# A change to a kernel

A Trainium2 kernel in raw Bass. Each change is traced through the code before it is run; then its result is given, and at the end why.

## The inputs

From the reference program:

~~~python
D_MODEL = 1024
BATCH = 1
SEQ = 512
DEPTH = 1
DEC_BATCH = 1
DEC_SEQ = 32
PAST_LEN = 128
CHUNK = 64
WINDOW = 128
WIN_CHUNKS = WINDOW // CHUNK
BAND = (WIN_CHUNKS + 1) * CHUNK
D_MIX = D_MODEL
HEAD_DIM = 64
N_HEADS = 8
N_KV_HEADS = 2
GQA_GROUP = N_HEADS // N_KV_HEADS
D_ATTN = N_HEADS * HEAD_DIM
D_KV = N_KV_HEADS * HEAD_DIM
D_CONV = D_MIX - D_ATTN
CONV_WIDTH = 3
D_FF = 2816
D_PLE = 256
RMS_EPS = 1e-6
ATTN_SCALE = HEAD_DIM ** -0.5
Q_END = D_ATTN
K_END = Q_END + D_KV
V_END = K_END + D_KV
B_END = V_END + D_CONV
C_END = B_END + D_CONV
D_IN = C_END + D_CONV
kernel_name = 'hymba_swa_sink_shortconv_macaron_ple_step'
_drawn_inputs = setup_inputs
def setup_inputs(seed: int = 0) -> dict:
    key = jax.random.key(seed)
    ks = iter(jax.random.split(key, 40))
    nrm = lambda shape, scale=1.0: jax.random.normal(next(ks), shape, jnp.float32) * scale
    gain = lambda dim: 1.0 + nrm((DEPTH, dim), 0.01)
    return {
        'x_prompt': nrm((BATCH, SEQ, D_MODEL)),
        'x_sample': nrm((DEC_BATCH, DEC_SEQ, D_MODEL)),
        'cache_attn_k': nrm((DEPTH, DEC_BATCH, WINDOW, N_KV_HEADS, HEAD_DIM)),
        'cache_attn_v': nrm((DEPTH, DEC_BATCH, WINDOW, N_KV_HEADS, HEAD_DIM)),
        'cache_conv': nrm((DEPTH, DEC_BATCH, CONV_WIDTH - 1, D_CONV)),
        'p_prompt': nrm((DEPTH, BATCH, SEQ, D_PLE)),
        'p_sample': nrm((DEPTH, DEC_BATCH, DEC_SEQ, D_PLE)),
        'norm_ffn1_pre': gain(D_MODEL),
        'w_ffn1_gate_up': nrm((DEPTH, D_MODEL, 2 * D_FF), D_MODEL ** -0.5),
        'w_ffn1_down': nrm((DEPTH, D_FF, D_MODEL), D_FF ** -0.5),
        'norm_ffn1_post': gain(D_MODEL),
        'norm_mix_pre': gain(D_MODEL),
        'w_in': nrm((DEPTH, D_MODEL, D_IN), D_MODEL ** -0.5),
        'conv_w': nrm((DEPTH, CONV_WIDTH, D_CONV), CONV_WIDTH ** -0.5),
        'attn_sinks': nrm((DEPTH, N_HEADS), 0.5),
        'norm_attn_out': gain(D_ATTN),
        'norm_conv_out': gain(D_CONV),
        'w_out': nrm((DEPTH, D_MIX, D_MODEL), D_MIX ** -0.5),
        'norm_mix_post': gain(D_MODEL),
        'norm_ffn2_pre': gain(D_MODEL),
        'w_ffn2_gate_up': nrm((DEPTH, D_MODEL, 2 * D_FF), D_MODEL ** -0.5),
        'w_ffn2_down': nrm((DEPTH, D_FF, D_MODEL), D_FF ** -0.5),
        'norm_ffn2_post': gain(D_MODEL),
        'norm_ple_pre': gain(D_MODEL),
        'w_ple_gate': nrm((DEPTH, D_MODEL, D_MODEL), D_MODEL ** -0.5),
        'w_ple_proj': nrm((DEPTH, D_PLE, D_MODEL), D_PLE ** -0.5),
        'norm_ple_post': gain(D_MODEL),
    }
def setup_inputs(seed=0):
    import zlib
    import numpy as np
    out = dict(_drawn_inputs(seed))
    spreads = {}
    factors = {'norm_ffn1_pre': 5.996,
     'norm_ffn1_post': 8.0,
     'norm_mix_pre': 3.765,
     'attn_sinks': 64.0,
     'norm_attn_out': 198.06,
     'norm_conv_out': 198.196,
     'norm_mix_post': 46.658,
     'norm_ffn2_pre': 197.291,
     'norm_ffn2_post': 200.0,
     'norm_ple_pre': 171.639,
     'norm_ple_post': 200.0,
     'cache_conv': 4.669}
    for name, (base, spread) in spreads.items():
        noise = np.random.default_rng([zlib.crc32(name.encode()), seed]).standard_normal(out[name].shape)
        drawn = base * np.exp(spread * noise) if base else spread * noise
        out[name] = __import__('jax').numpy.asarray(drawn.astype(out[name].dtype))
    for name, factor in factors.items():
        out[name] = (out[name] * factor).astype(out[name].dtype)
    return out
~~~

## The kernel

This version passes the check below. Parts that the changes do not touch are left out, as marked.

~~~python
from contextlib import ExitStack
import concourse.bass as bass
from concourse import mybir
F32 = mybir.dt.float32
F32R = mybir.dt.float32r
ALU = mybir.AluOpType
ACT = mybir.ActivationFunctionType
AX_X = mybir.AxisListType.X
P = 128
SLOTS = 4
MAXK = 11
A, B = 0, 1
def encoder_layer(nc, t):
# ... lines 14 to 19 left out
    KF = FF // P
# ... lines 21 to 34 left out
    NCL = 5
    NJ = KF - NCL
    STAGES = [("up1", 2 * KF, 4 * NCL, KD), ("down1", 0, 2 * KD, 0), ("mix", len(MIX), 2 * len(MIX), KD),
              ("out", KD, 2 * KD, KD), ("up2", 2 * KF, 4 * NCL, KD), ("down2", 0, 2 * KD, 0),
              ("ple", KD, 4 * KD, KD + KP)]
    C0, U0, stage_of, width_of, loads_of = {}, {}, [], [], []
    chunks = units = 0
    for name, n, un, kt in STAGES:
        C0[name], U0[name] = chunks, units
        chunks, units = chunks + n, units + un
        stage_of += [name] * n
        width_of += [kt] * n
        loads_of += [{"out": 3, "ple": 2}.get(name, 2 if name == "mix" and MIX[j][0] == "q" else 1)
                     for j in range(n)]
    NCHUNK = chunks
# ... lines 50 to 55 stand in the diff
    def job_of(c):
        j = c - C0[stage_of[c]]
        return j // 2 - NCL if stage_of[c][:2] == "up" and j >= 2 * NCL else None
    split_no = []
    for c in range(NCHUNK):
        split_no.append((split_no[-1] if c else 0) + (job_of(c) is None))
    HK, CT, NP = KD, KF - 2 * KD, KD // 2
    WIDE = [(p, i) for p in (1, 2, 6, 7, 5, 4, 3) for i in range(NP)]
    PLAIN = [("even", i, h) for g in (0, 2) for h in (A, B) for i in (g, g + 1)] + \
            [("odd", i, h) for h in (A, B) for i in range(NP)]
    WEIGHTS_OF = [(p, i) for p in (1, 2, "even", 6, 7, 5, 4, "odd", 3) for i in range(NP)]
    NRING = 7 * NP
    QSUMS = [("s0", 0), ("x", 0), ("s0", 1), ("x", 1), ("s3", 0), ("s3", 1), ("s0", 2), ("x", 2), ("s3", 2),
             ("s0", 3), ("x", 3), ("s3", 3)] + [("s1", i) for i in range(NP)]
    TORDER = (1, 2, 6, 7, 5, 4, 3)
    PAIRS = [(i, h) for g in range(0, NCL, 2) for h in (0, 1) for i in range(g, min(g + 2, NCL))]
    SEVEN = [(j - late, p) for j in range(NJ)
             for p, late in ((1, 0), (2, 0), (3, 1), (6, 0), (4, 1), (7, 0), (5, 0)) if j >= late][:-2] + \
            [(NJ - 1, p) for p in (5, 7, 3, 4)]
    def nth(j, p):
        return SEVEN.index((j, p)) + 1
    def wide(p, i):
        return len(SEVEN) + WIDE.index((p, i)) + 1
    def plain(s, kind, i, h):
        return U0[s] + PLAIN.index((kind, i, h)) + 1
# ... lines 81 to 96 left out
    FFN = {"up1": 0, "down1": 0, "up2": 1, "down2": 1}
    SQ0 = {"start": 0, "down1": 16, "mix": 48, "out": 64, "down2": 96, "ple": 128}
    Y0 = {"down1": 0, "out": 2 * KD, "down2": 4 * KD}
    PAIR0 = {"up1": 0, "up2": 2 * NCL, "ple": 4 * NCL}
    AFTER_DOWN = {"mix": "down1", "ple": "down2"}
    SUM0 = {"start": 0, "down1": 2, "mix": 6, "out": 10, "down2": 14, "ple": 18}
# ... lines 103 to 109 left out
    with ctx:
        def sb(name, shape, dt=F32):
            return ctx.enter_context(nc.sbuf_tensor(name, shape, dt))
        def sem(name):
            return ctx.enter_context(nc.semaphore(name))
        def at(offset, *shapes):
            with ExitStack() as o:
                if offset:
                    o.enter_context(nc.sbuf_tensor(f"before_{shapes[0][0]}", [P, offset // 4], F32))
                tiles = [o.enter_context(nc.sbuf_tensor(n, s, d)) for n, s, d in shapes]
            return tiles if len(tiles) > 1 else tiles[0]
# ... lines 121 to 132 left out
        RAW, WEIGHTS = 0, SLOTS * MAXK * P * 4
        X_LO = WEIGHTS + 2 * SLOTS * MAXK * P * 4
        X_HI_B = X_LO + KD * TILE
# ... lines 136 to 138 left out
        BLK = 4 * P
        JOB = 2 * 7 * BLK * 4
        raw = at(RAW, ("raw", [P, SLOTS, MAXK, P], F32))
        w_split = at(WEIGHTS, ("w_split", [P, SLOTS, 2, MAXK, P], F32R))
        x_lo = at(X_LO, ("x_lo", [P, KD, T], F32R))
        x_hi_b = at(X_HI_B, ("x_hi_b", [P, 2, T], F32R))
        x_hi_a = at(X_HI_A, ("x_hi_a", [P, KD - 2, T], F32R))
# ... lines 146 to 161 stand in the diff
        odd_last_raw = at(UPPER + 14 * TILE, ("odd_last_raw", [P, 2, CT, P], F32))
        odd_last_lo = at(UPPER + 14 * TILE, ("odd_last_lo", [P, 2, CT, P], F32R))
        last_hi = at(UPPER + 18 * TILE, ("last_hi", [P, 2, HK, P], F32R))
        th0, th1 = at(UPPER, ("th0", [P, HK, HT], F32R)), at(UPPER + 8 * TILE, ("th1", [P, HK, HT], F32R))
        ts2, ts2_lo = at(UPPER + 4 * TILE, ("ts2", [P, HK, HT], F32)), at(UPPER + 4 * TILE, ("ts2_lo", [P, HK, HT], F32R))
        ts3, ts3_lo = at(UPPER + 14 * TILE, ("ts3", [P, HK, HT], F32)), at(UPPER + 14 * TILE, ("ts3_lo", [P, HK, HT], F32R))
        ts4, ts4_lo = at(UPPER + 18 * TILE, ("ts4", [P, HK, HT], F32)), at(UPPER + 18 * TILE, ("ts4_lo", [P, HK, HT], F32R))
# ... lines 169 to 175 left out
        raw_up, s31 = at(RAW, ("raw_up", [P, SLOTS, KD, P], F32), ("s31", [P, 2, BLK], F32))
        x12 = at(RAW + SLOTS * KD * P * 4, ("x12", [P, 4, HT], F32))
        w_up, s24_first = at(WEIGHTS, ("w_up", [P, 3, 2, KD, P], F32R), ("s24_first", [P, 2, BLK], F32))
        odd_blocks, even_blocks, kept, s24_rest = at(
            WEIGHTS, ("odd_blocks", [P, 2, 7, BLK], F32R), ("even_blocks", [P, 2, 7, BLK], F32R),
            ("kept", [P, 4, HT], F32), ("s24_rest", [P, 2, BLK], F32))
        w_up3 = at(WEIGHTS + 2 * JOB, ("w_up3", [P, 2, KD, P], F32R))
# ... lines 183 to 188 left out
        m_lo = at(X_LO, ("m_lo", [P, KD, T], F32R))
# ... lines 190 to 217 left out
        def chunk_raw(c):
            return (raw_up if stage_of[c][:2] == "up" else raw)[:, slot_of[c], 0:width_of[c], :]
        EARLY = range(C0["up2"], C0["up2"] + 3)
        def chunk_part(c, part):
            if stage_of[c][:2] != "up":
                return w_split[:, slot_of[c], part, 0:width_of[c], :]
# ... lines 224 to 227 left out
            return w_up3[:, part] if slot_of[c] == 3 else w_up[:, slot_of[c], part]
# ... lines 229 to 235 left out
        def job_raw(s, j):
            slot = slot_of[C0[s] + 2 * (NCL + j)]
# ... lines 238 to 253 left out
        p2_bank = misc[:, 3, 0:HT]
        def first_bank(i):
            return bank[:, i, 0:HT]
        def other_bank(i):
            return misc[:, i, 0:HT]
# ... lines 259 to 265 stand in the diff
            return (sum_first_lo if lo else sum_first, narrow(h_lo if lo else h_raw, 0),
                    narrow(h_lo if lo else h_raw, 1), sum_last_lo if lo else sum_last)[i][:]
        def weights_at(b, lo):
            kind, i = b
            if kind == "even":
                return narrow(h_lo if lo else h_raw, i)[:, 0:CT] if i < 2 else (even_lo if lo else even_raw)[:, i - 2]
            if kind == "odd":
# ... lines 273 to 275 left out
            return quad(quads_lo if lo else quads, {1: 0, 2: 1, 7: 0, 5: 2, 4: 3, 3: 1}[kind], i)
        def weights_hi(b):
            kind, i = b
            if kind == "odd":
                return odd_lo[:, i, 1] if i < 3 else odd_last_lo[:, 1]
            if kind == 3:
                return h_lo[:, 0:HK, HT + i * P:HT + (i + 1) * P] if i < 2 else last_hi[:, i - 2]
            place = ring[:, WEIGHTS_OF.index(b) % 3]
            return place[:, 0:CT] if kind == "even" else place
        def h_quad(h, q):
            return h[:, q // 2 * HK:(q // 2 + 1) * HK, q % 2 * HT:(q % 2 + 1) * HT]
# ... lines 287 to 294 left out
        def y_down(m, h):
            i = m // 2
            if h == A:
                return h_raw[:, HK + i, 0:HT] if m % 2 else y_even_a[:, i, :]
            return y_odd_b[:, i, :] if m % 2 else h_raw[:, HK + NP + i, 0:HT]
        def y_mix(m, h):
            return y_out[:, m, h * HT:(h + 1) * HT]
        w_loaded = [sem(f"w_loaded{s}") for s in range(SLOTS)]
        hi_made, lo_made = sem("hi_made"), sem("lo_made")
        unit_done = sem("unit_done")
# ... lines 305 to 318 left out
        block_lo_made = [sem("block_lo_made1"), sem("block_lo_made2")]
        product_done = [sem("product_done1"), sem("product_done2")]
        p1_kept, u2_kept, u4_kept = ([sem(f"{n}{i}") for i in (1, 2)] for n in ("p1_kept", "u2_kept", "u4_kept"))
        gate_a_made, gate_a_act, gate_b_act = ([sem(f"{n}{i}") for i in (1, 2)]
# ... lines 323 to 329 stand in the diff
        p1_copied, u2_copied, u4_copied, even_b_copied = sem("p1_copied"), sem("u2_copied"), sem("u4_copied"), sem("even_b_copied")
        c22_made, y_ready = sem("c22_made"), sem("y_ready")
        z_ready, z_part, conv_step = sem("z_ready"), sem("z_part"), sem("conv_step")
        rows_made, padded, sinks_made = sem("rows_made"), sem("padded"), sem("sinks_made")
# ... lines 334 to 372 left out
        up = {s: t[w][0].rearrange("(k p) (h f c) -> h f p k c", p=P, h=2, c=P)
              for s, w in (("up1", "w_ffn1_gate_up"), ("up2", "w_ffn2_gate_up"))}
        w_down = {s: t[w][0].rearrange("(k p) (m c) -> m p k c", p=P, c=P)
# ... lines 376 to 378 left out
        def chunk_loads(c):
            s, j, slot = stage_of[c], c - C0[stage_of[c]], raw[:, slot_of[c]]
            cols = slice(j * P, j * P + P)
            if s == "mix":
# ... lines 383 to 398 left out
        def used(c):
            s, j = stage_of[c], c - C0[stage_of[c]]
            if s == "ple":
                return unit_done, U0[s] + 4 * PLE_UNITS.index((j // 2, B)) + 2 + j % 2 + 1, 8
            if s == "mix":
                return unit_done, U0[s] + MIX_UNITS.index((MIX[j], B)) + 1, 8
            i, pos = divmod(j, 4)
            rest = min(4, (KD if s == "out" else 2 * NCL) - 4 * i)
            return unit_done, U0[s] + 8 * i + rest + pos + 1, 8
# ... lines 408 to 425 left out
        TOKEN_SUMS = [((0, 1), misc[:, 3, 0:2]), ((2, 3, 4), bank[:, 2:4, 0:1].rearrange("p b c -> p (b c)"))]
# ... lines 427 to 433 left out
        def sum_place(n):
            if n == OWN_SUMS[1]:
                return 0
            return 2 * (n % 2) if SUM0["mix"] <= n < SUM0["out"] else SUM_HALF[n]
# ... lines 438 to 447 left out
        def _(sp):
            def wait_raw(c):
                b, s = before[c], stage_of[c]
                if b is None:
# ... lines 452 to 458 stand in the diff
                    sp.wait_ge(lo_made, split_no[b])
            def load_up(s, first, last):
                for c in range(C0[s] + first, C0[s] + last):
                    j = c - C0[s]
                    wait_raw(c)
                    sp.dma_start(raw_up[:, slot_of[c]], up[s][j % 2, j // 2]).then_inc(w_loaded[slot_of[c]], 16)
            def load_quads(d, q):
# ... lines 466 to 478 stand in the diff
                load_plain(d, "even", 2), load_plain(d, "even", 3)
# ... lines 480 to 487 stand in the diff
                for i in range(NP):
                    load_plain(d, "odd", i)
            def load_short(cs):
                for c in cs:
                    wait_raw(c)
                    for dst, src in chunk_loads(c):
                        sp.dma_start(dst, src).then_inc(w_loaded[slot_of[c]], 16)
            def load_gains():
                rows = "a (k p) -> (a k) p"
                for name in ("norm_ffn1_post", "norm_mix_pre", "norm_mix_post", "norm_ffn2_pre", "norm_ffn2_post",
                             "norm_ple_pre", "norm_ple_post"):
                    sp.dma_start(g_rows[COL[name]:COL[name] + KD, :], t[name].rearrange(rows, p=P)).then_inc(g_in, 16)
                for name, n, src in (("norm_conv_out", KA, t["norm_conv_out"].rearrange(rows, p=P)),
                                     ("conv_w", 3 * KA, t["conv_w"].rearrange("a j (k p) -> (a j k) p", p=P)),
                                     ("cache_conv", 2 * KA, t["cache_conv"].rearrange("a b j (k p) -> (a b j k) p", p=P))):
                    sp.dma_start(g_rows[COL[name]:COL[name] + n, :], src).then_inc(g_in, 16)
                at = COL["norm_attn_out"]
                for e in range(2):
                    sp.dma_start(g_rows[at:at + KA, e * DH:(e + 1) * DH],
                                 t["norm_attn_out"][0, e * DA // 2:(e + 1) * DA // 2].rearrange("(k p) -> k p", p=DH))\
                        .then_inc(g_in, 16)
                for name in "kv":
                    sp.dma_start(t[f"new_{name}_sample"][0, 0, 0:WINDOW - DEC], t[f"cache_attn_{name}"][0, 0, DEC:WINDOW])\
                        .then_inc(state_moved, 16)
            for i in range(XT - 1):
                if i == XT - 2:
                    load_up("up1", 0, 2)
                sp.dma_start(x_tok[:, i, :], t["x_prompt"][0, i * P:(i + 1) * P, :]).then_inc(x_in[i], 16)
            sp.dma_start(x_tok[0:DEC, XT - 1, :], t["x_sample"][0]).then_inc(x_in[XT - 1], 16)
            for n, (s, d) in enumerate((("up1", "down1"), ("up2", "down2"))):
                load_up(s, 2 if s == "up1" else 0, SLOTS)
                if s == "up1":
                    load_gains()
                load_up(s, SLOTS, 2 * KF)
                load_down(n, d)
                if s == "up1":
                    mix, flat, rows = C0["mix"], "a b w g d -> (a b w) (g d)", "a b j (k p) -> (a b j k) p"
                    load_short(range(mix, mix + SLOTS))
                    load_short(range(mix + SLOTS, mix + 2 * SLOTS))
                    sp.wait_ge(r_ready, 2 * KD)
                    for name, dst in (("k", k_cache), ("v", v_cache)):
                        sp.dma_start(dst[:], t[f"cache_attn_{name}"][0, 0].rearrange("w g d -> w (g d)")).then_inc(cache_in, 16)
                    sp.dma_start(sinks[:], t["attn_sinks"].to_broadcast([P, 8])).then_inc(sink_in, 16)
                    load_short(range(mix + 2 * SLOTS, mix + 4 * SLOTS))
                    sp.wait_ge(band_ready, 3)
                    for name, prompt, sample in (("k", k_new[:], k_own[:]), ("v", v_band[:, NCH - 2, :], v_own[:])):
                        sp.dma_start(t[f"new_{name}_prompt"].rearrange(flat), prompt).then_inc(state_stored, 16)
                        sp.dma_start(t[f"new_{name}_sample"].rearrange(flat)[WINDOW - DEC:WINDOW, :], sample)\
                            .then_inc(state_stored, 16)
                    load_short(range(mix + 4 * SLOTS, C0["up2"]))
                    sp.wait_ge(conv_out, 1)
# ... lines 539 to 550 stand in the diff
                    cols = slice(part * D // 2, (part + 1) * D // 2)
                    if tt < XT - 1:
                        sp.wait_ge(out_made, 2 * tt + part + 1)
                    else:
                        sp.wait_ge(sample_made, part + 1)
                    sp.dma_start(dst[:, cols], out_tok[0:token_tile(tt), tt, cols]).then_inc(stored, 16)
            sp.wait_ge(stored, 16 * 2 * XT)
            sp.wait_ge(state_moved, 16 * 2)
        @block.gpsimd
        def _(pool):
# ... lines 561 to 586 left out
            def weight_sums(n, s):
                for j in range(NJ):
# ... lines 589 to 601 left out
            pool.wait_ge(unit_done, U0["mix"])
# ... lines 603 to 607 left out
            for j, (n, k) in enumerate(MIX_SQUARES):
                add(SQ0["mix"] + j, ssm[:, n, :], k == 0)
            for h in (A, B):
                run(SQ0["out"] + 4 * h, h, 4, True)
            for j, (kind, h, k) in enumerate(OUT_SQUARES):
# ... lines 613 to 618 left out
            for g in range(2):
                for h in (A, B):
                    run(SQ0["ple"] + 8 * g + 4 * h, h, 2 if (g, h) == (1, B) else 4, g == 0)
# ... lines 622 to 625 left out
                nc.gpsimd.tensor_tensor(out, sample_y(part), out, ALU.add).then_inc(sample_made, 1)
        @block.scalar
        def _(act):
            def split_hi(c, i=0):
# ... lines 630 to 636 stand in the diff
                    act.wait_ge(unit_done, U0["out"] + 2 * KD - 1)
                elif c - EARLY[0] in (4, 5, 7):
                    act.wait_ge(unit_done, U0["up2"])
                elif b is not None:
# ... lines 641 to 676 left out
            def block_hi(n, s, j, m):
                if m == 0:
                    c = C0[s] + 2 * (NCL + j)
                    act.wait_ge(w_loaded[slot_of[c]], loaded_value(c))
# ... lines 681 to 684 left out
                if j == 1:
                    act.wait_ge(unit_done, U0[s] + 4 * NCL)
                if j > 1:
                    act.wait_ge(product_done[n], nth(j - 2, (2, 5, 3, 4)[m]))
                nc.scalar.activation(job_blocks(j, 0, *SPLITS[m]), split_source(s, j, m), ACT.Copy)\
                    .then_inc(block_hi_made[n], 1)
            def keep_p1(n, j):
                act.wait_ge(product_done[n], nth(j, 1))
# ... lines 693 to 695 left out
            def keep_u2(n, j):
                act.wait_ge(product_done[n], nth(j, 6))
# ... lines 698 to 700 left out
            def keep_u4(n, j):
                act.wait_ge(product_done[n], nth(j, 5))
# ... lines 703 to 708 left out
            def job_gate_b(n, j):
                act.wait_ge(product_done[n], nth(j, 3))
                if j > 1:
                    act.wait_ge(h_job_made[n], j - 1)
                nc.scalar.activation(gate_at(j)[:, 1, :], chain_bank(j), ACT.Silu).then_inc(gate_b_act[n], 1)
            def last_use(n, s, b):
                if b[0] == "even":
                    return unit_done, plain(s, "even", b[1], B)
# ... lines 717 to 728 stand in the diff
                    act.wait_ge(product_done[n], nth(NJ - 2, 4))
                elif at < NRING + NP and kind != "odd":
                    act.wait_ge(*last_use(n, s, WEIGHTS_OF[at - 3]))
                elif kind == 3:
                    act.wait_ge(product_done[n], wide(5, NP - 1) if i < 2 else wide(4, NP - 1))
                nc.scalar.activation(weights_hi(b), weights_at(b, False), ACT.Copy).then_inc(weights_hi_made, 1)
            def tokens_high(n, p):
                if p in (1, 2):
                    act.wait_ge(h_made, PAIR0[("up1", "up2")[n]] + 2 * NCL)
                    act.wait_ge(product_done[n], nth(NJ - 1, p + 1))
                else:
                    act.wait_ge(product_done[n], wide(TORDER[TORDER.index(p) - 2], NP - 1))
                if p in (1, 2, 3):
                    act.wait_ge(h_job_made[n], (HK if p == 1 else 2 * HK) - NCL)
# ... lines 743 to 745 left out
            def rest_high(n, part):
                a, b = 2 * HK + part * 3, 2 * HK + part * 3 + 3
                act.wait_ge(product_done[n], len(SEVEN))
                act.wait_ge(h_job_made[n], b - NCL)
                nc.scalar.activation(rest_hi[:, part * 3:part * 3 + 3], h_raw[:, a:b], ACT.Copy).then_inc(rest_hi_made, 1)
            def copy_bank(n, p, i, dst, semaphore):
                act.wait_ge(product_done[n], wide(p, i))
# ... lines 753 to 759 left out
            def even_b_copy(n, i):
                act.wait_ge(unit_done, plain(("down1", "down2")[n], "even", i, B))
# ... lines 762 to 765 left out
            def jobs(n, s):
                for j in range(NJ - 1):
# ... lines 768 to 783 left out
                j = NJ - 1
# ... lines 785 to 796 left out
            def wide_jobs(n, s):
# ... lines 798 to 829 left out
                for i in range(NP):
                    weights_high(n, ("odd", i))
# ... lines 832 to 835 left out
            def evacuate(u, y_tile, s, i=0):
                act.wait_ge(unit_done, i * 4 + (u + 1))
# ... lines 838 to 952 left out
            def mix_squares(first, last):
                for j in range(first, last):
# ... lines 955 to 960 left out
                    square(half(ac, kind * KA + k, h), SQ0["mix"] + j).then_inc(squared, 1)
# ... lines 962 to 1056 left out
            def ple_gate(g):
                for m in range(2):
                    act.wait_ge(g_scaled, PAIR0["ple"] + 2 * g + m + 1)
                    nc.scalar.activation(tG[:, m, :], tG[:, m, :], ACT.Sigmoid).then_inc(gate_act, 1)
            def ple_square(g):
                i, h = PLE_UNITS[g]
                if g == 2 * DOWN_GROUPS - 1:
                    for m in range(2):
                        act.wait_ge(h_made, PAIR0["ple"] + 2 * g + m + 1)
                        nc.scalar.activation(late[:, m, LATE:LATE + HT], half(y_ple, 2 * i + m, h), ACT.Square)\
                            .then_inc(late_squared, 1)
                for m in range(2):
                    act.wait_ge(h_made, PAIR0["ple"] + 2 * g + m + 1)
                    y = half(y_ple, 2 * i + m, h)
                    if g < 2 * DOWN_GROUPS - 1:
                        square(y, SQ0["ple"] + 2 * g + m).then_inc(squared, 1)
# ... lines 1073 to 1079 left out
            def token_roots(k):
                act.wait_ge(sum_done, sums_asked(SUM0["ple"] + k))
                tiles, columns = TOKEN_SUMS[k]
# ... lines 1083 to 1117 left out
        def _(dve):
# ... lines 1119 to 1140 left out
            def chain_lo(ci, h, ks=range(KD)):
                for k in ks:
                    dve.wait_ge(*hi_mark(ci, h, k))
                    nc.vector.scalar_tensor_tensor(x_low(ci, k, h), half(r, k, h), gain(CHAIN[ci][1], k),
                                                   x_high(ci, k, h).bitcast(F32), ALU.mult, ALU.subtract)\
                        .then_inc(x_ready, 1)
            def up_scale(s, p):
# ... lines 1148 to 1150 left out
                dve.wait_ge(unit_done, u + 1)
                nc.vector.tensor_tensor(tG[:, p % 2, :], psum(u), by, ALU.mult).then_inc(g_scaled, 1)
                dve.wait_ge(unit_done, u + 2)
# ... lines 1154 to 1181 left out
            def first_sums(n, s, j):
                for c in (C0[s] + 2 * (NCL + j), C0[s] + 2 * (NCL + j) + 1):
                    dve.wait_ge(w_loaded[slot_of[c]], loaded_value(c))
# ... lines 1185 to 1204 left out
            def job_c11(n, j):
                dve.wait_ge(product_done[n], nth(j, 2))
# ... lines 1207 to 1212 left out
            def job_c22(n, j):
                dve.wait_ge(product_done[n], nth(j, 7))
# ... lines 1215 to 1217 left out
            def job_c21(n, j):
                dve.wait_ge(product_done[n], nth(j, 4))
# ... lines 1220 to 1228 left out
            def tokens_sum(n, i):
# ... lines 1230 to 1235 left out
                if i == 2:
                    dve.wait_ge(product_done[n], nth(NJ - 1, 7))
                    dve.wait_ge(h_job_made[n], 2 * HK - NCL)
# ... lines 1239 to 1244 left out
                if i == 4:
                    dve.wait_ge(product_done[n], wide(1, NP - 1))
# ... lines 1247 to 1251 left out
            def rest_low(n, part):
                a, b = 2 * HK + part * 3, 2 * HK + part * 3 + 3
# ... lines 1254 to 1258 left out
                    dve.wait_ge(weights_hi_made, weights_no(n, b))
                    nc.vector.tensor_tensor(weights_at(b, True), weights_at(b, False), weights_hi(b).bitcast(F32), ALU.subtract)\
                        .then_inc(weights_lo_made, 1)
            def quad_sum(n, kind, i):
# ... lines 1263 to 1273 stand in the diff
                    dst, x, y = sum_x(i), a0, a3
                if kind == "s3":
                    dve.wait_ge(quad_in[1], 16 * NP * (2 * n + 2))
                    dve.wait_ge(quad_summed, qsum_no(n, "x", i))
                    dst, x, y = a1, sum_x(i), a1
                if kind == "s1":
                    dst, x, y = a2, a2, a3
                nc.vector.tensor_tensor(dst, x, y, ALU.add).then_inc(quad_summed, 1)
            def jobs(n, s):
                for j in range(NJ - 1):
# ... lines 1284 to 1303 left out
                j = NJ - 1
# ... lines 1305 to 1315 left out
            def even_a(n, s, i):
                dve.wait_ge(unit_done, plain(s, "even", i, A))
                dve.wait_ge(p1_copied, NP * n + i + 1)
                y = y_down(2 * i, A)
                nc.vector.tensor_tensor(y, other_bank(i), y, ALU.add).then_inc(y_ready, 1)
            def make_c22(n, s, i):
                dve.wait_ge(product_done[n], wide(7, i))
# ... lines 1323 to 1325 left out
            def odd_a(n, s, i):
                dve.wait_ge(unit_done, plain(s, "odd", i, A))
# ... lines 1328 to 1330 left out
            def odd_b(n, s, i):
                dve.wait_ge(unit_done, plain(s, "odd", i, B))
# ... lines 1333 to 1335 left out
            def even_b(n, s, i):
                dve.wait_ge(product_done[n], wide(3, i))
                dve.wait_ge(even_b_copied, NP * n + i + 1)
                y = y_down(2 * i, B)
                nc.vector.tensor_tensor(y, first_bank(i), y, ALU.add).then_inc(y_ready, 1)
            def wide_jobs(n, s):
# ... lines 1342 to 1347 left out
                weights_low(n, (2, 2))
                rest_low(n, 0)
                weights_low(n, (2, 3))
                rest_low(n, 1)
# ... lines 1352 to 1359 stand in the diff
                quad_sum(n, "s3", 0)
                weights_low(n, (6, 0))
                even_a(n, s, 3)
                quad_sum(n, "s3", 1)
                weights_low(n, (6, 1))
                quad_sum(n, "s0", 2), quad_sum(n, "x", 2), quad_sum(n, "s3", 2)
                weights_low(n, (6, 2))
                quad_sum(n, "s0", 3), quad_sum(n, "x", 3), quad_sum(n, "s3", 3)
# ... lines 1368 to 1370 left out
                quad_sum(n, "s1", 0)
# ... lines 1372 to 1374 left out
                quad_sum(n, "s1", 1)
                weights_low(n, (5, 1))
                quad_sum(n, "s1", 2)
                weights_low(n, (5, 2))
                quad_sum(n, "s1", 3)
# ... lines 1380 to 1388 left out
                weights_low(n, *(("odd", i) for i in range(NP)))
# ... lines 1390 to 1395 left out
            def second_half(c, step=None, i=0):
                for j in range(4):
                    split_lo(c + SLOTS + j, i)
# ... lines 1399 to 1402 left out
            def up_stage(n, s, d, ci, y, n_pre):
                c0 = C0[s]
                if ci:
                    chain_r(ci, B, y, n_pre - 2, {3: lambda: (chain_lo(ci, A), invert(n_pre - 1, rpre[:, A, :]),
                                                              up_scale(s, 0)), 4: lambda: up_scale(s, 1)})
                    scaled_x(n, ci, B21)
                    chain_lo(ci, B)
                    up_hidden(s, 0)
                else:
                    up_scale(s, 0)
                    chain_lo(ci, B, range(0, 2))
                    up_scale(s, 1)
                    up_hidden(s, 0), up_hidden(s, 1)
                    chain_lo(ci, B, range(2, KD))
# ... lines 1417 to 1460 left out
            def down_stage(s, ci):
                n, c1, with_p = FFN[s], C0["ple" if s == "down2" else "mix"], s == "down2"
                wide_jobs(n, s)
                odd_b(n, s, 0)
                chain_r(ci, A, y_down, SUM0[s], {0: lambda: odd_b(n, s, 1), 2: lambda: odd_b(n, s, 2), 5: lambda: odd_b(n, s, 3)})
                split_lo(c1)
                even_b(n, s, 0)
# ... lines 1468 to 1480 stand in the diff
                else:
                    split_lo(c1 + 3)
            def rest_of_gains():
                rest = slice(KD, nrows)
# ... lines 1485 to 1505 left out
            chain_lo(0, A, range(0, 4))
            split_lo(2)
            chain_lo(0, A, range(4, KD))
# ... lines 1509 to 1517 left out
            def evacuate(v):
                (tile, h), u = MIX_UNITS[v], U0["mix"] + v
                kind, j = tile[0], int(tile[1:] or 0)
                dve.wait_ge(unit_done, u + 1)
# ... lines 1522 to 1552 left out
                for n, (a, b) in enumerate(ranges):
# ... lines 1554 to 1682 left out
            def ple_gate(g):
                dve.wait_ge(h_made, PAIR0["ple"] + 2 * g)
                for m in range(2):
                    u = U0["ple"] + 4 * g + m
                    dve.wait_ge(unit_done, u + 1)
                    nc.vector.tensor_tensor(tG[:, m, :], psum(u), rpre[:, PLE_UNITS[g][1], :], ALU.mult)\
                        .then_inc(g_scaled, 1)
            def ple_mul(g):
                i, h = PLE_UNITS[g]
                for m in range(2):
                    u = U0["ple"] + 4 * g + 2 + m
                    dve.wait_ge(gate_act, PAIR0["ple"] + 2 * g + m + 1)
                    dve.wait_ge(unit_done, u + 1)
                    nc.vector.tensor_tensor(half(y_ple, 2 * i + m, h), psum(u), tG[:, m, :], ALU.mult).then_inc(h_made, 1)
            def token_inverse(k):
                dve.wait_ge(tok_rooted, k + 1)
                tiles = TOKEN_SUMS[k][0]
# ... lines 1700 to 1734 left out
        def _(pe):
            def product(u, tiles, hooks=None, marks=None):
# ... lines 1737 to 1746 left out
                mm.then_inc(unit_done, 1)
# ... lines 1748 to 1783 left out
            def lo_pass(u, c, low, h, wait=None):
# ... lines 1785 to 1789 left out
                mm.then_inc(unit_done, 1)
# ... lines 1791 to 1821 left out
            def seven(n, s):
                for j, p in SEVEN:
# ... lines 1824 to 1852 left out
                    mm.then_inc(product_done[n], 1)
# ... lines 1854 to 1897 left out
            def wide_products(n, p, hooks={}):
                for i in range(NP):
# ... lines 1900 to 1902 left out
                    if p == 1 and i == 0:
                        pe.wait_ge(gate_b_act[n], NJ)
                    if p == 1 and i == 2:
                        pe.wait_ge(up_a_made[n], NJ)
                    if p == 2 and i == 3:
                        pe.wait_ge(gate_a_made[n], NJ)
# ... lines 1909 to 1919 left out
                    terms((other_bank if p in (2, 7, 4) else first_bank)(i), (p, i), lambda k: hi[:, k, :], lambda k: lo[:, k, :],
                          HK, p in (1, 2, 7), hooks.get(i, {})).then_inc(product_done[n], 1)
            def plain_products(n, s, kind, i, h, hooks={}):
# ... lines 1923 to 1931 left out
                terms(out, (kind, i), lambda k: half(rest_hi, k, h), lambda k: half(h_lo, 2 * HK + k, h), CT, h == B, hooks)\
                    .then_inc(unit_done, 1)
# ... lines 1934 to 1985 left out
            def scores(d):
# ... lines 1987 to 1989 left out
                else:
                    pe.wait_ge(inverted, SUM0["mix"])
# ... lines 1992 to 2049 left out
            def mix_ready(v):
                tile, h = MIX_UNITS[v]
                if h == A:
                    pe.wait_ge(lo_made, split_no[C0["mix"] + MIX.index(tile)])
# ... lines 2054 to 2065 left out
                product(U0["mix"] + v, x_tiles(1, C0["mix"] + MIX.index(tile), h))
# ... lines 2067 to 2127 left out
            def ple_ready(v):
                g, pos = divmod(v, 4)
                i, h = PLE_UNITS[g]
                if h == A and pos < 2:
                    pe.wait_ge(lo_made, split_no[C0["ple"] + 2 * i + pos])
                if v < 4:
                    pe.wait_ge(y_ready, Y0["down2"] + 2 * KD - 3 + v)
                else:
                    pe.wait_ge(g_scaled if pos < 2 else h_made, PAIR0["ple"] + 2 * (g - 1) + pos % 2 + 1)
# ... lines 2137 to 2146 left out
            def turn_y(tt, ks):
                n, last = token_tile(tt), ks[-1] == KD - 1
                if ks[0] == 0:
# ... lines 2150 to 2154 left out
                    if tt == 4:
                        pe.wait_ge(g_scaled, PAIR0["ple"] + 2 * 2 * DOWN_GROUPS)
# ... lines 2157 to 2166 left out
            def first_token_sums():
                pe.wait_ge(summed, SUMMED[SUM0["ple"]])
# ... lines 2169 to 2172 left out
            def last_token_sums():
                pe.wait_ge(summed, SUMMED[SUM0["ple"] + 1] - 2)
                pe.wait_ge(late_padded, 1)
                for tt in (2, 3):
                    pe.wait_ge(h_made, PAIR0["ple"] + 2 * 2 * DOWN_GROUPS - 3 + tt)
# ... lines 2178 to 2245 left out
~~~

## The check

Each version is built for the chip and then run in the instruction-level simulator with its race detector on. The run must end, and the outputs must be finite and agree with the reference within bounds. A version can fail by a data race, a semaphore race, a deadlock, NaN or inf, wrong values, a read of memory that it has not written, or a refusal by the build. The simulator fills memory that was never written with NaN and refuses most reads of bytes that still belong to an earlier tile. The race detector takes semaphore waits and drains, with what follows from them, as order. Queue order serves between TensorE's matmuls and transposes, except in the row-tile case below; on another engine it does not order a compute instruction's write after an earlier compute instruction's read, whatever the distance. It also counts as data races, when nothing orders them, two engines on one PSUM bank and 32-partition quadrant, reads included; two matmuls from different row tiles of one tiling mode into one bank and quadrant; and two Pool instructions in which different Q7 cores both read or both write the same 16 partitions, the cores being counted from each operand's start partition. A wait on an engine's compute instruction covers its earlier compute instructions. Most reads of SBUF or PSUM bytes last written under another tensor's name are refused, padding included.

## Change 1, to the kernel above

~~~diff
--- before.py
+++ after.py
@@ -50,6 +50,7 @@
     DOWN_GROUPS = KD // 2
     LEAD = 3
     slot_of = [(c + (2 if c >= C0["mix"] + MIX.index("b2") else 0)) % SLOTS for c in range(NCHUNK)]
+    slot_of = [s if stage_of[c][:2] == "up" else (0, 3, 1, 2)[s] for c, s in enumerate(slot_of)]
     before = [max([b for b in range(c) if slot_of[b] == slot_of[c]], default=None) for c in range(NCHUNK)]
     def loaded_value(c):
         return 16 * sum(loads_of[b] for b in range(c + 1) if slot_of[b] == slot_of[c])
@@ -146,16 +147,12 @@
         h_raw = at(LOWER, ("h_raw", [P, KF, T], F32))
         h_lo = at(LOWER, ("h_lo", [P, KF, T], F32R))
         KIB = 1024
-        quads = [at(RAW, ("quad0", [P, NP, HK, P], F32)), at(WEIGHTS + JOB, ("quad1", [P, NP, HK, P], F32)),
-                 at(X_LO, ("quad2", [P, NP, HK, P], F32)),
-                 (at(WEIGHTS + 16 * KIB, ("quad3", [P, NP - 1, HK, P], F32)), at(X_LO + 16 * KIB, ("quad3_last", [P, 1, HK, P], F32)))]
-        quads_lo = [at(RAW, ("quad0_lo", [P, NP, HK, P], F32R)), at(WEIGHTS + JOB, ("quad1_lo", [P, NP, HK, P], F32R)),
-                    at(X_LO, ("quad2_lo", [P, NP, HK, P], F32R)),
-                    (at(WEIGHTS + 16 * KIB, ("quad3_lo", [P, NP - 1, HK, P], F32R)),
-                     at(X_LO + 16 * KIB, ("quad3_last_lo", [P, 1, HK, P], F32R)))]
+        QUADS_AT = (RAW, WEIGHTS + 12 * KIB, X_LO, WEIGHTS + JOB)
+        quads = [at(a, (f"quad{q}", [P, NP, HK, P], F32)) for q, a in enumerate(QUADS_AT)]
+        quads_lo = [at(a, (f"quad{q}_lo", [P, NP, HK, P], F32R)) for q, a in enumerate(QUADS_AT)]
         ring = at(WEIGHTS, ("ring", [P, 3, HK, P], F32R))
-        sum_first, sum_last = at(WEIGHTS + 12 * KIB, ("sum_first", [P, HK, P], F32)), at(RAW + 16 * KIB, ("sum_last", [P, HK, P], F32))
-        sum_first_lo = at(WEIGHTS + 12 * KIB, ("sum_first_lo", [P, HK, P], F32R))
+        sum_first, sum_last = at(X_LO + 16 * KIB, ("sum_first", [P, HK, P], F32)), at(RAW + 16 * KIB, ("sum_last", [P, HK, P], F32))
+        sum_first_lo = at(X_LO + 16 * KIB, ("sum_first_lo", [P, HK, P], F32R))
         sum_last_lo = at(RAW + 16 * KIB, ("sum_last_lo", [P, HK, P], F32R))
         even_raw, even_lo = at(RAW + 16 * KIB, ("even_raw", [P, 2, CT, P], F32)), at(RAW + 16 * KIB, ("even_lo", [P, 2, CT, P], F32R))
         odd_raw, odd_lo = at(RAW, ("odd_raw", [P, 3, 2, CT, P], F32)), at(RAW, ("odd_lo", [P, 3, 2, CT, P], F32R))
@@ -259,7 +256,7 @@
         def odd_b_bank(i):
             return misc[:, (1, 2, 3, 1)[i], 0:HT]
         def quad(tiles, q, i):
-            return tiles[q][:, i] if q < 3 else tiles[q][i // (NP - 1)][:, i % (NP - 1)]
+            return tiles[q][:, i]
         def narrow(h, j):
             return h[:, 0:HK, j * P:(j + 1) * P]
         def sum_x(i, lo=False):
@@ -323,7 +320,8 @@
                                                for n in ("gate_a_made", "gate_a_act", "gate_b_act"))
         up_b_made, up_a_made, h_job_made = ([sem(f"{n}{i}") for i in (1, 2)]
                                             for n in ("up_b_made", "up_a_made", "h_job_made"))
-        quad_in, plain_in = [sem(f"quad_in{i}") for i in range(4)], [sem(f"plain_in{i}") for i in range(NP)]
+        quad_in, plain_in = [sem(f"quad_in{i}") for i in range(3)], [sem(f"plain_in{i}") for i in range(NP)]
+        pair_in = [sem(f"pair_in{i}") for i in range(NP)]
         weights_hi_made, weights_lo_made, quad_summed = sem("weights_hi_made"), sem("weights_lo_made"), sem("quad_summed")
         tokens_summed, tokens_hi_made, tokens_lo_made = sem("tokens_summed"), sem("tokens_hi_made"), sem("tokens_lo_made")
         rest_hi_made, rest_lo_made = sem("rest_hi_made"), sem("rest_lo_made")
@@ -452,7 +450,7 @@
                     return
                 if s in AFTER_DOWN and c < C0[s] + SLOTS:
                     d = AFTER_DOWN[s]
-                    sp.wait_ge(unit_done, plain(d, "odd", min(c - C0[s], 2), B))
+                    sp.wait_ge(unit_done, plain(d, "odd", min(slot_of[c], 2), B))
                 elif job_of(b) is not None:
                     sp.wait_ge(block_lo_made[FFN[s]], 4 * (job_of(b) + 1))
                 else:
@@ -466,13 +464,17 @@
                 half, odd = q % 2, q // 2
                 for i in range(NP):
                     sp.dma_start(quad(quads, q, i), w_down[d][2 * i + odd][:, half * HK:(half + 1) * HK]).then_inc(quad_in[q], 16)
+            def load_sum_pairs(d):
+                for i in range(NP):
+                    sp.dma_start(quad(quads, 0, i), w_down[d][2 * i][:, 0:HK]).then_inc(pair_in[i], 16)
+                    sp.dma_start(quad(quads, 3, i), w_down[d][2 * i + 1][:, HK:2 * HK]).then_inc(pair_in[i], 16)
             def load_plain(d, kind, i):
                 sp.dma_start(weights_at((kind, i), False), w_down[d][2 * i + (kind == "odd")][:, 2 * HK:KF])\
                     .then_inc(plain_in[i], 16)
             def load_down(n, d):
                 sp.wait_ge(block_lo_made[n], 4 * NJ)
                 load_quads(d, 0)
-                sp.wait_ge(product_done[n], len(SEVEN))
+                sp.wait_ge(product_done[n], nth(NJ - 2, 4))
                 load_quads(d, 1)
                 sp.wait_ge(up_a_made[n], NJ)
                 load_quads(d, 2)
@@ -480,8 +482,8 @@
                 sp.wait_ge(tokens_summed, 5 * (n + 1))
                 load_plain(d, "even", 0), load_plain(d, "even", 1)
                 sp.wait_ge(product_done[n], wide(1, NP - 1))
-                load_quads(d, 0)
-                load_quads(d, 3)
+                sp.wait_ge(product_done[n], len(SEVEN))
+                load_sum_pairs(d)
                 sp.wait_ge(product_done[n], wide(2, NP - 1))
                 load_quads(d, 1)
                 sp.wait_ge(product_done[n], wide(7, NP - 1))
@@ -539,12 +541,11 @@
                     for name, at in (("prompt", 0), ("sample", 2 * KA)):
                         sp.dma_start(t[f"new_conv_{name}"].rearrange(rows, p=P), conv_new[at:at + 2 * KA, :])\
                             .then_inc(state_stored, 16)
-            load_short(range(C0["ple"], C0["ple"] + SLOTS))
             sp.wait_ge(unit_done, plain("down2", "odd", NP - 1, A))
             sp.dma_start(p_tok[:, 0:XT - 1, 0:KP * P], t["p_prompt"][0, 0].rearrange("(i p) n -> p i n", p=P))\
                 .then_inc(p_in, 16)
             sp.dma_start(p_tok[0:DEC, XT - 1, 0:KP * P], t["p_sample"][0, 0]).then_inc(p_in, 16)
-            load_short(range(C0["ple"] + SLOTS, NCHUNK))
+            load_short(range(C0["ple"], NCHUNK))
             for tt in (0, 1, 2, XT - 1, 3):
                 dst = t["y_prompt"][0, tt * P:(tt + 1) * P, :] if tt < XT - 1 else t["y_sample"][0]
                 for part in range(2):
@@ -630,7 +631,7 @@
                 act.wait_ge(w_loaded[slot_of[c]], i * 16 + loaded_value(c))
                 s, b = stage_of[c], before[c]
                 if s in AFTER_DOWN and c < C0[s] + SLOTS:
-                    act.wait_ge(product_done[FFN[AFTER_DOWN[s]]], (wide(4, NP - 1), wide(4, NP - 1), wide(3, 0), wide(3, NP - 1))[c - C0[s]])
+                    act.wait_ge(product_done[FFN[AFTER_DOWN[s]]], (wide(4, NP - 1), wide(3, 1), wide(3, NP - 1), wide(4, NP - 1))[slot_of[c]])
                 elif c in EARLY:
                     act.wait_ge(state_stored, 16 * 6)
                 elif c == EARLY[-1] + 1:
@@ -717,12 +718,14 @@
                 return product_done[n], wide(*b)
             def weights_high(n, b):
                 (kind, i), s, at = b, ("down1", "down2")[n], WEIGHTS_OF.index(b)
-                if kind in (1, 2):
-                    act.wait_ge(quad_in[kind - 1], 16 * NP * (2 * n + 1))
+                if kind == 1:
+                    act.wait_ge(quad_in[0], 16 * NP * (n + 1))
+                elif kind == 2:
+                    act.wait_ge(quad_in[1], 16 * NP * (2 * n + 1))
                 elif kind in ("even", "odd"):
                     act.wait_ge(plain_in[i], 16 * (2 * n + 1 + (kind == "odd")))
                 elif kind == 4:
-                    act.wait_ge(quad_in[3], 16 * NP * (n + 1))
+                    act.wait_ge(pair_in[i], 32 * (n + 1))
                 else:
                     act.wait_ge(quad_summed, qsum_no(n, {6: "x", 7: "s0", 5: "s1", 3: "s3"}[kind], i))
                 if at < 3:
@@ -1263,11 +1266,10 @@
                 s = ("down1", "down2")[n]
                 a0, a1, a2, a3 = (quad(quads, q, i) for q in range(4))
                 if kind == "s0":
-                    dve.wait_ge(quad_in[0], 16 * NP * (2 * n + 2))
+                    dve.wait_ge(pair_in[i], 32 * (n + 1))
                     dve.wait_ge(quad_in[2], 16 * NP * (n + 1))
                     dst, x, y = a0, a0, a2
                 if kind == "x":
-                    dve.wait_ge(quad_in[3], 16 * NP * (n + 1))
                     dve.wait_ge(quad_summed, qsum_no(n, "s0", i))
                     if i:
                         dve.wait_ge(unit_done, plain(s, "even", i - 1 if i < 3 else 3, B))
@@ -1352,8 +1354,10 @@
                 weights_low(n, ("even", 0), ("even", 1))
                 tokens_low(n, 6)
                 weights_low(n, ("even", 2))
-                even_a(n, s, 0), even_a(n, s, 1)
-                quad_sum(n, "s0", 0), quad_sum(n, "x", 0)
+                even_a(n, s, 0)
+                quad_sum(n, "s0", 0)
+                even_a(n, s, 1)
+                quad_sum(n, "x", 0)
                 weights_low(n, ("even", 3))
                 quad_sum(n, "s0", 1), quad_sum(n, "x", 1)
                 even_a(n, s, 2)
@@ -1468,13 +1472,14 @@
                 if with_p:
                     p_lo(0)
                 chain_lo(ci, A, range(0, 3))
+                even_b(n, s, 1)
                 split_lo(c1 + 1)
-                even_b(n, s, 1)
-                chain_lo(ci, A, range(3, 6))
                 even_b(n, s, 2)
+                chain_lo(ci, A, range(3, 5))
+                even_b(n, s, 3)
                 split_lo(c1 + 2)
+                chain_lo(ci, A, range(5, 6))
                 invert(SUM0[s] + 1, rpre[:, A, :])
-                even_b(n, s, 3)
                 chain_lo(ci, A, range(6, KD))
                 if with_p:
                     p_lo(1), p_lo(2)
~~~

### Trace

1. Diff order. `slot_of` gets a permutation (0,3,1,2) for the non-up chunks. Quad1 moves to `WEIGHTS + 12 * KIB`, quad3 becomes one tile at `WEIGHTS + JOB`, and `sum_first` moves to `X_LO + 16 * KIB`. `quad` loses its special case. `quad_in` shrinks to three, and `pair_in[4]` is new. `wait_raw` and `split_hi` use `slot_of[c]`. `load_down` waits change and `load_sum_pairs` is new. The ple loads move behind `p_tok`. The waits of `weights_high` and `quad_sum` change. `even_a`, `even_b`, `split_lo`, `chain_lo` and `invert` are reordered on VectorE.

2. Addresses per partition. With T=544, TILE=2176 B, HK=8 and NP=4: RAW=0, WEIGHTS=22K, X_LO=66K, JOB=28K. New map: quad0 0–16K, ring 22–34K, quad1 34–50K, quad3 50–66K, quad2 66–82K, sum_first 82–86K, sum_last 16–20K. The live tiles are disjoint. `odd_blocks` is 22–50K, `even_blocks` 50–78K, `kept` 78–82.25K, `s24_rest` 82.25–86.25K. No tile grows past the old extents.

3. Can quad1 be loaded after `nth(NJ - 2, 4)`? NJ=17, so job 15 is odd and job 16 even. Job 1 waits for the up units at `4 * NCL`, which fits `odd_blocks` lying over `w_up`. In `SEVEN`, (15,4) is the last product of job 15. The `block_lo_made` wait at 4*17 covers the block writes. Job 16 sits at 50–78K, clear of 34–50K. The load is ordered.

4. Quad2 (66–82K) overlaps job 16's blocks and `kept`, and its load lost the `len(SEVEN)` wait in front. What remains is `sp.wait_ge(up_a_made[n], NJ)`. `job_c21` waits `nth(j, 4)`, and (16,4) is the last entry of `SEVEN`. The increment line is left out, but four products feed the four outputs, and `gate_b_act` and `job_c22` take 3 and 7. So up A is c21, and the wait implies all of `SEVEN` and the `kept` reads.

5. Quad3 at 50–66K needs job 16 finished: `wide(1, NP - 1)` exceeds `len(SEVEN)`, and the explicit wait repeats it. Quad0 is reloaded after all p=1 products, as before. Quad1's second load follows `wide(2, NP - 1)`.

6. Semaphore counts. `quad_in[0]` now gets 64 per n, and `weights_high` kind 1 waits 64(n+1). `pair_in[i]` gets two DMAs, 32 per n, waited at 32(n+1). The Trainium skill's DMA page warns that two DMAs sharing a semaphore give a meaningless partial count; here only the full total of both is awaited. `quad_in[1]` stays 64(2n+1), then 64(2n+2). `quad_in[3]` has no printed user left.

7. Does `x` read a3 without a wait? `s0` of the same i waits `pair_in[i]` earlier on VectorE, and `QSUMS` puts s0 before x. `s1` comes later still. `x` for i=0 writes sum_first over `kept` and `s24_rest`. Its wait on `quad_summed` for s0 covers earlier VectorE reads, and the `pair_in` and `quad_in[2]` chain covers job 16. Splitting `even_a(0)` and `even_a(1)` around s0 leaves the quad_summed order intact.

8. sum_first against the following `x_lo`/`m_lo`, whose k=7 tile reaches 83K. Sum_first feeds p=6; `chain_lo` comes after `even_b(n, s, 0)`, which waits `wide(3, 0)`. That closes it. Reads use the names last written: sum_first, then sum_first_lo in place.

9. w_split slots of 11K: slot 0 22–33K, 1 33–44K, 2 44–55K, 3 55–66K; part 1 starts 5.5K in. The first four chunks take slots 0,3,1,2, assuming 18 mix chunks, which the `b2` shift suggests.
 - slot 0 over the ring: `wide(4, NP - 1)`.
 - slot 3 (55–60K, 60.5–65.5K) over quad3, used for p=4: `wide(4, NP - 1)`.
 - slot 1 hi (33–38K) over quad1 i=0: `wide(3, 1)` suffices.
 - slot 2 over quad1 i=2,3 and quad3: `wide(3, NP - 1)`.

10. Suspicion: slot 1's lo half, 38.5–43.5K for ple, touches quad1 i=1 and i=2 (42–46K), while ScalarE waited only for (3,1). The VectorE order is now `even_b` 2, `even_b` 3, then `split_lo(c1 + 2)`; `even_b` waits `wide(3, i)`. Closed by `even_b` 2 ahead of the split. `split_lo(c1 + 1)` writes slot 3, already free.

11. Raw slots of 5.5K over odd_raw of 6K each: slot 0 needs i=0, slot 1 i=0,1, slot 2 i=1,2, slot 3 i=2. `min(slot_of[c], 2)` gives 0,1,2,2.

12. Out to up2: raw_up slots are 4K. Out's last chunks hold slots 0,3,1,2. up2's fourth chunk (12–16K) overlaps raw slot 2, yet its `before` is the chunk in slot 3. The SP queue already waited for slot 2's chunk at the third load, so this is ordered. `loaded_value`, `before` and `used` are computed from `slot_of` or from unit positions.

13. The p_tok load formerly stood behind waits reaching `plain("down2", "odd", 2, B)`; now only `odd, NP - 1, A` precedes it. p_tok's address is left out, so no fault can be shown. The explicit wait was kept and is meaningful only in the new position.

14. Deadlock? `even_b(3)` now precedes `invert` and `chain_lo` 5. That would close a cycle only if TensorE needed those before (3,3). Mix and ple products need the splits and come after; the queue order there is left out. On ScalarE, the third chunk waits (3,1) instead of (3,0), and the fourth still (3,3).

15. Weighing: every printed overlap closes. The riskiest access is slot 1's lo write over quad1 i=2, closed by `even_b(n, s, 2)` ahead of `split_lo(c1 + 2)`. What is left is p_tok's earlier load and left-out uses of particular slots. The forecast is that the version passes.

Verdict before the run: it passes the check (chance of passing: 77 in 100).

### Result

The version failed with a data race.

~~~text
RaceCondition: Single-core race (core 0)
WRITE(w_up) without proper synchronization with prior op READ(w_split) which is PE instruction #4311, but this WRITE is only synchronized with PE instructions through #4309.
Prior Instruction I-10846 :  PE Matmult out=[dt.float32@bank_set+1536:[[2048, 128], [1, 272]]] in=[dt.float32r@m_lo_set+272:[[4352, 128], [1, 272]], dt.float32r@w_split_set+5632:[[11264, 128], [1, 128]]] start_tensor_calc=False stop_tensor_calc=False tile_size=(128, 128) tile_position=(0, 0) 
Current Instruction I-4796 : DVE TensorTensor wait:S[hi_made]>=40 out=[dt.float32r@w_up_set+5120:[[6144, 128], [1, 1024]]] in=[dt.float32@raw_up_set+3072:[[4096, 128], [1, 1024]], dt.float32@w_up_set+4096:[[6144, 128], [1, 1024]]] op=AluOpType.subtract  update:S[lo_made]++1
  F
~~~

## Trying a fix

The write at `w_up`+5120 is place 2's low half, 20–24 KiB into WEIGHTS. The TensorE read at `w_split`+5632 is slot 2's high half, from 22 KiB, with `m_lo`: likely the `out` stage. With the likely 18 mix chunks, `hi_made` 40 is the split of chunk `EARLY[-1] + 1`, which left-out lines likely put in place 2. Its ScalarE wait is `U0["out"] + 2 * KD - 1`, all units but the last. By `used`, the last unit reads `out` chunk 7. The new `slot_of` line moves that chunk from slot 3 to slot 2, so #4311 lies beyond the covered #4309. A repair can cover the last unit. Raising this wait keeps the permutation and orders both halves, since `split_lo` follows `hi_made`; chunks 4, 5 and 7 already wait that far.

~~~diff
--- before.py
+++ after.py
@@ -636,5 +636,5 @@
                     act.wait_ge(state_stored, 16 * 6)
                 elif c == EARLY[-1] + 1:
-                    act.wait_ge(unit_done, U0["out"] + 2 * KD - 1)
+                    act.wait_ge(unit_done, U0["out"] + 2 * KD)
                 elif c - EARLY[0] in (4, 5, 7):
                     act.wait_ge(unit_done, U0["up2"])
~~~

The high split of this chunk now waits for all 16 `out` units, and its low split waits for that high split, so every read of `w_split` slot 2 in that stage precedes both writes. No count or address changes. The new risk is a deadlock, if the last unit needs a ScalarE or VectorE instruction queued behind this split; that order is left out. The earlier `p_tok` load may also hide a second race. Passing is likelier than not. Chance of passing: 80 in 100.

The patched version passed the check.

The run confirms that waiting for the last `out` unit removes the reported race and deadlocks nothing; it was not run on a chip. The patch cures the fault and keeps the whole permutation. It gives up the overlap of this chunk's high split with that unit. The `slot_of` line is another place to mend. The message shows the write in place 2; that there are 18 mix chunks, and that chunk `EARLY[-1] + 1` is the one in that place, was inferred, because the lines that settle it are left out. No run tested the earlier `p_tok` load alone.

## Why change 1 failed

The deciding rule, that a wait before reusing bytes must cover their last reader, comes from the code and the message. Before the change the last `out` chunk sat in slot 3, at 55K, beyond the end of `w_up` at 46K, and slot 2 held the chunk whose last use the wait covered. The Trainium skill's architecture page calls unsynchronised access to the same memory by independent engines a real hazard, so a chip could compute wrong sums (not run).

The trace in hindsight. Step 12 failed. It treated "Out to up2" as a question about raw slots and closed it with "this is ordered". The raw argument holds, but the `w_split` to `w_up` handover was never checked. It also accepted that "`loaded_value`, `before` and `used` are computed from `slot_of` or from unit positions", overlooking a wait that is not derived from slots: `act.wait_ge(unit_done, U0["out"] + 2 * KD - 1)`, printed in the kernel listing; its condition `elif c == EARLY[-1] + 1:` is the last line of a hunk. The patched version changes that wait and nothing else.

Step 12 itself wrote the order 0,3,1,2, which was enough to see that the last `out` chunk had moved. Step 9 checked the `w_split` slots only against the down stage. Step 15's "every printed overlap closes" is therefore false. The down-stage byte ranges recount correctly.

To carry over. When a slot permutation is applied to several stages, check every handover to a differently laid out tile, and look for hard-coded unit waits that assume which chunk a slot holds.
